# A change to a kernel

A Trainium2 kernel in Tile. Each change is traced through the code before it is run; then its result is given, and at the end why.

## The inputs

From the reference program:

~~~python
D_MODEL = 2048
BATCH = 1
SEQ = 256
DEPTH = 1
DEC_BATCH = 8
DEC_SEQ = 8
PAST_LEN = 1024
PAGE_SIZE = 128
D_CONV = D_MODEL // 2
CONV_WIDTH = 3
HEAD_DIM = 64
N_HEADS = (D_MODEL // 2) // HEAD_DIM
N_KV_HEADS = N_HEADS // 4
GROUP = N_HEADS // N_KV_HEADS
D_ATTN = N_HEADS * HEAD_DIM
D_KV = N_KV_HEADS * HEAD_DIM
WINDOW = 128
NUM_BUCKETS = 32
MAX_DISTANCE = 128
D_FF = -(-8 * D_MODEL // (3 * 256)) * 256
EPS = 1e-6
SPLIT_SIZES = (D_CONV, D_CONV, D_CONV, D_ATTN, D_KV, D_KV, D_MODEL, D_MODEL)
D_IN_PROJ = 3 * D_CONV + D_ATTN + 2 * D_KV + 2 * D_MODEL
kernel_name = 'hybrid_shortconv_swa_sink_decoder_step'
_drawn_inputs = setup_inputs
def setup_inputs(seed: int = 0) -> dict:
    key = jax.random.key(seed)
    ks = jax.random.split(key, 20)
    f32 = jnp.float32
    wc = min(WINDOW, PAST_LEN)
    def nrm(k, shape, scale):
        return jax.random.normal(k, shape, f32) * scale
    return {
        'x_prompt': nrm(ks[0], (BATCH, SEQ, D_MODEL), 1.0),
        'x_sample': nrm(ks[1], (DEC_BATCH, DEC_SEQ, D_MODEL), 1.0),
        'cache_k': nrm(ks[2], (DEPTH, DEC_BATCH, wc, N_KV_HEADS, HEAD_DIM), 1.0),
        'cache_v': nrm(ks[3], (DEPTH, DEC_BATCH, wc, N_KV_HEADS, HEAD_DIM), 1.0),
        'state_conv': nrm(ks[4], (DEPTH, DEC_BATCH, CONV_WIDTH - 1, D_CONV), 1.0),
        'rel_bias': nrm(ks[5], (NUM_BUCKETS, N_HEADS), 0.5),
        'w_in': nrm(ks[6], (DEPTH, D_MODEL, D_IN_PROJ), D_MODEL ** -0.5),
        'w_conv': nrm(ks[7], (DEPTH, CONV_WIDTH, D_CONV), CONV_WIDTH ** -0.5),
        'w_conv_out': nrm(ks[8], (DEPTH, D_CONV, D_MODEL), D_CONV ** -0.5),
        'sinks': nrm(ks[9], (DEPTH, N_HEADS), 0.5),
        'w_attn_out': nrm(ks[10], (DEPTH, D_ATTN, D_MODEL), D_ATTN ** -0.5),
        'w_o': nrm(ks[11], (DEPTH, D_MODEL, D_MODEL), D_MODEL ** -0.5),
        'g_mix': 1.0 + nrm(ks[12], (DEPTH, D_MODEL), 0.02),
        'g_ffn': 1.0 + nrm(ks[13], (DEPTH, D_MODEL), 0.02),
        'w_gate': nrm(ks[14], (DEPTH, D_MODEL, D_FF), D_MODEL ** -0.5),
        'w_up': nrm(ks[15], (DEPTH, D_MODEL, D_FF), D_MODEL ** -0.5),
        'w_down': nrm(ks[16], (DEPTH, D_FF, D_MODEL), D_FF ** -0.5),
        'g_final': 1.0 + nrm(ks[17], (D_MODEL,), 0.02),
    }
def setup_inputs(seed=0):
    import zlib
    import numpy as np
    out = dict(_drawn_inputs(seed))
    spreads = {}
    factors = {'sinks': 8.0, 'g_ffn': 4.149, 'g_final': 2.825}
    for name, (base, spread) in spreads.items():
        noise = np.random.default_rng([zlib.crc32(name.encode()), seed]).standard_normal(out[name].shape)
        drawn = base * np.exp(spread * noise) if base else spread * noise
        out[name] = __import__('jax').numpy.asarray(drawn.astype(out[name].dtype))
    for name, factor in factors.items():
        out[name] = (out[name] * factor).astype(out[name].dtype)
    return out
~~~

## The kernel

This version passes the check below. Parts that the changes do not touch are left out, as marked.

~~~python
import math
from contextlib import ExitStack
import concourse.bass as bass
import concourse.tile as tile
from concourse import mybir
from concourse._compat import with_exitstack
F32 = mybir.dt.float32
F32R = mybir.dt.float32r
AF = mybir.ActivationFunctionType
ALU = mybir.AluOpType
AX = mybir.AxisListType
PSUM = bass.MemoryType.PSUM
D = 2048
TP, NB, TS = 256, 8, 8
T = TP + NB * TS
DC = 1024
NH, NKV, HD, GRP = 16, 4, 64, 4
DKV = NKV * HD
WIN = 128
NBK = 32
FF = 5632
EPS = 1e-6
NEG = -1.0e30
P = 128
KC = D // P
CW = 256
KT = 4
O_B, O_C, O_H, O_Q = 0, DC, 2 * DC, 3 * DC
O_K = O_Q + NH * HD
O_V = O_K + DKV
O_GC = O_V + DKV
O_GA = O_GC + D
EL = 384
TOK = [(0, 128), (128, 128), (256, 64)]
@with_exitstack
def hybrid_layer(ctx: ExitStack, tc: tile.TileContext, a: dict, o: list):
    nc = tc.nc
    y_p, y_s, nk_p, nv_p, ncv_p, nk_s, nv_s, ncv_s = o
    w_in = a["w_in"][0]
    w_co = a["w_conv_out"][0]
    w_ao = a["w_attn_out"][0]
    w_o = a["w_o"][0]
    w_g = a["w_gate"][0]
    w_u = a["w_up"][0]
    w_d = a["w_down"][0]
    cst = ctx.enter_context(tc.tile_pool(name="cst", bufs=1))
    wp = ctx.enter_context(tc.tile_pool(name="wp", bufs=3))
    wk = ctx.enter_context(tc.tile_pool(name="wk", bufs=2))
    acc = ctx.enter_context(tc.tile_pool(name="acc", bufs=4, space=PSUM))
    aux = ctx.enter_context(tc.tile_pool(name="aux", bufs=4, space=PSUM))
    dr = ctx.enter_context(tc.tile_pool(name="dr", bufs=1, space=bass.MemoryType.DRAM))
    def ps_acc(name):
        return acc.tile([P, 512], F32, tag="acc", name=name)
    def ps_aux(name):
        return aux.tile([P, 512], F32, tag="aux", name=name)
    uid = [0]
    def u(s):
        uid[0] += 1
        return f"{s}_{uid[0]}"
    def after(*marks):
        es = ExitStack()
        for m in marks:
            es.enter_context(tc.issue_after(m.ins))
        return es
    UL = TP + 2 + NB * (TS + 2)
    def tmp(tag, name):
        return wk.tile([P, UL], F32, tag=tag, name=u(name))
    def raw_tile():
        return wp.tile([P, KT, CW], F32, tag="wraw", name=u("wraw"), bufs=4)
    def part_tiles():
        hi = wp.tile([P, KT, CW], F32R, tag="whi", name=u("whi"), bufs=3)
        lo = wp.tile([P, KT, CW], F32R, tag="wlo", name=u("wlo"), bufs=3)
        return hi, lo
    def split_to(hi, lo, src):
        last["hi"] = nc.scalar.activation(hi, src, AF.Copy)
        last["lo"] = nc.vector.tensor_sub(lo, src, hi.bitcast(F32))
    def load_cols(w, k0, n, c0, behind=()):
        raw = raw_tile()
        nc.sync.dma_start(
            raw[:, :n, :],
            w[k0 * P:(k0 + n) * P, c0:c0 + CW].rearrange("(k p) n -> p k n", p=P),
        )
        hi, lo = part_tiles()
        with after(*behind):
            split_to(hi[:, :n, :], lo[:, :n, :], raw[:, :n, :])
        return hi, lo
    side_work = [None]
    pending = []
    last = {}
    def tick():
        if side_work[0] is not None:
            with after(*last.values()):
                next(side_work[0], None)
    def product(load, nk, xh, xl, name, tiles=None, loaded=None, before=None):
        ps = [ps_acc(u(name)) for _ in range(2)]
        k0 = 0
        for n in tiles or [min(KT, nk - k) for k in range(0, nk, KT)]:
            hi, lo = load(k0, n)
            if loaded:
                loaded()
            order = [(k, c) for k in range(n) for c in range(2)]
            if k0 + n == nk:
                order.sort(key=lambda kc: kc[1])
            for k, c in order:
                kc = k0 + k
                if before and c == 0:
                    before(kc)
                for i, (w, x) in enumerate(((hi, xh), (hi, xl), (lo, xh))):
                    last["mm"] = nc.tensor.matmul(
                        ps[c][:, :T], w[:, k, c * P:(c + 1) * P], x(kc),
                        start=(kc == 0 and i == 0), stop=(kc == nk - 1 and i == 2),
                    )
            k0 += n
            while pending:
                with after(last["lo"]):
                    pending.pop(0)()
            tick()
        return ps
    def flip(ap):
        *rest, (step, n) = ap.ap
        return bass.AP(ap.tensor, ap.offset + (n - 1) * step, [*rest, (-step, n)])
    ident = cst.tile([P, P], F32, name="ident")
    nc.gpsimd.memset(ident, 0.0)
    ident_in = nc.gpsimd.affine_select(
        out=ident, in_=ident, compare_op=ALU.not_equal, fill=1.0, base=0, pattern=[[-1, P]],
        channel_multiplier=1,
    )
    ones = cst.tile([P, P], F32, name="ones")
    nc.vector.memset(ones, 1.0)
    busy = cst.tile([P, 512], mybir.dt.bfloat16, name="busy")
    nc.vector.memset(busy, 1.0)
    vecs = cst.tile([P, 56], F32, name="vecs")
# ... lines 133 to 135 left out
    st_sb = cst.tile([P, 8, 2 * NB], F32, name="st_sb")
    sink_bc = cst.tile([P, NH], F32, name="sink_bc")
    nsink = cst.tile([P, NH], F32, name="nsink")
    sink_s = cst.tile([P, 1], F32, name="sink_s")
    bias_s = cst.tile([P, WIN + TS], F32, name="bias_s")
    blk = cst.tile([64, NB], F32, name="blk")
    rb = cst.tile([P, T], F32, name="rb")
    rbsq = cst.tile([P, T], F32, name="rbsq")
    rbq = cst.tile([P, T], F32, name="rbq")
    def rstd_of(ss, shape, name, pool, out=None):
        v = pool.tile(shape, F32, tag=f"rs_v{shape[1]}", name=u(name))
        nc.vector.tensor_scalar(v, ss, 1.0 / D, EPS, op0=ALU.mult, op1=ALU.add)
        return inv_root(v, shape, name, pool, out)
    def inv_root(v, shape, name, pool, out=None):
        s = pool.tile(shape, F32, tag=f"rs_s{shape[1]}", name=u(name))
        r = pool.tile(shape, F32, tag=f"rs_r{shape[1]}", name=u(name))
        nc.scalar.activation(s, v, AF.Sqrt)
        nc.vector.reciprocal(r, s)
        nc.vector.scalar_tensor_tensor(s, r, -0.5, r, op0=ALU.mult, op1=ALU.mult)
        nc.vector.tensor_mul(s, s, v)
        out = r if out is None else out
        nc.vector.scalar_tensor_tensor(out, s, 1.5, r, op0=ALU.add, op1=ALU.mult)
        return out
    xp = ctx.enter_context(tc.tile_pool(name="xp", bufs=1))
    xh_t = xp.tile([P, KC, T], F32R, tag="xh", name="xh_t")
    xl_t = xp.tile([P, KC, T], F32R, tag="xl", name="xl_t")
    hT = xp.tile([P, KC, T], F32, name="hT")
    e_scr = dr.tile([NH, EL], F32, name="e_scr")
    def xh(kc):
        return xh_t[:, kc, :]
    def xl(kc):
        return xl_t[:, kc, :]
    def in_pair(c0, name, **kw):
        return product(lambda k0, n: load_cols(w_in, k0, n, c0), KC, xh, xl, name, **kw)
    zp = ExitStack()
    zz = zp.enter_context(tc.tile_pool(name="zz", bufs=1, side="right"))
    qs = zz.tile([P, 2, NB, GRP * TS], F32, name="qs")
    kT = zz.tile([P, 2, T], F32, name="kT")
    vT = zz.tile([P, 2, T], F32, name="vT")
    vn = [zz.tile([P, DKV], F32, name=f"vn{t}") for t in range(3)]
    sp = ExitStack()
    st = sp.enter_context(tc.tile_pool(name="st", bufs=1))
    vrow = st.tile([56, P], F32, name="vrow")
    xs = [st.tile([P, D], F32, name=f"x{t}") for t in range(3)]
    nc.vector.memset(xs[2][64:, :], 0.0)
    XB = [2, 2, 4, 4, 4]
    def x_load(i):
        cs = slice(sum(XB[:i]) * P, sum(XB[:i + 1]) * P)
        for t, (t0, tn) in enumerate(TOK):
            src = a["x_prompt"][0, t0:t0 + tn, :] if t < 2 else a["x_sample"].flatten_outer_dims()
            eng = nc.scalar if i == 0 and t == 1 else nc.sync
            eng.dma_start(xs[t][:tn, cs], src[:, cs])
# ... lines 188 to 190 left out
    for _ in range(9):
# ... lines 192 to 196 left out
    def x_prep(kc):
        pt = ps_aux(u("pt"))
        for t in range(3):
            nc.tensor.transpose(pt[:, t * P:(t + 1) * P], xs[t][:, kc * P:(kc + 1) * P], ident)
        m1 = nc.scalar.activation(xh_t[:, kc, :], pt[:, :T], AF.Copy, scale=g_mix[:, kc:kc + 1])
        m2 = nc.vector.scalar_tensor_tensor(
            xl_t[:, kc, :], pt[:, :T], g_mix[:, kc:kc + 1], xh_t[:, kc, :].bitcast(F32),
            op0=ALU.mult, op1=ALU.subtract,
        )
        mark[kc] = (m1, m2)
        nc.vector.tensor_copy(hT[:, kc, :], pt[:, :T])
    CK = 2 * DKV
    def load_kv(k0, n):
        raw = wp.tile([P, KT // 2, CK], F32, tag="wraw", name=u("wraw"), bufs=4)
        nc.sync.dma_start(
            raw[:, :n, :], w_in[k0 * P:(k0 + n) * P, O_K:O_K + CK].rearrange("(k p) n -> p k n", p=P)
        )
        hi = wp.tile([P, KT // 2, CK], F32R, tag="whi", name=u("whi"), bufs=3)
        lo = wp.tile([P, KT // 2, CK], F32R, tag="wlo", name=u("wlo"), bufs=3)
        with after(*((vecs_in,) if k0 == 0 else mark[k0])):
            split_to(hi[:, :n, :], lo[:, :n, :], raw[:, :n, :])
        return hi, lo
    def kv_product(tiles, x_after):
        ps = [ps_acc(u("kv")) for _ in range(4)]
        k0 = 0
# ... lines 222 to 234 left out
                    last["mm"] = nc.tensor.matmul(
                        ps[c][:, :T], w[:, k, c * P:(c + 1) * P], x(kc),
                        start=(kc == 0 and m == 0), stop=(kc == KC - 1 and m == 2),
                    )
# ... lines 239 to 241 left out
    srow = st.tile([2 * NB, DC], F32, name="srow")
    rel = st.tile([NBK, NH], F32, name="rel")
    oh = st.tile([NBK, WIN], F32, name="oh")
# ... lines 245 to 254 left out
    ss = st.tile([P, 3, 4], F32, name="ss")
    nc.vector.memset(ss, 0.5)
    def squares(h):
        for t, (t0, tn) in enumerate(TOK):
            junk = wk.tile([P, 512], F32, tag="junk", name=u("junk"), bufs=1)
            nc.scalar.activation(
                junk[:tn, :], xs[t][:tn, h * 512:(h + 1) * 512], AF.Square, accum_out=ss[:tn, t, h:h + 1]
            )
    def start_rest():
# ... lines 264 to 275 left out
        e_sb = st.tile([NH, EL], F32, name="e_sb")
# ... lines 277 to 292 left out
        s3 = st.tile([P, 3], F32, name="s3")
        nc.vector.tensor_reduce(s3, ss, axis=AX.X, op=ALU.add)
# ... lines 295 to 297 left out
        for t, (t0, tn) in enumerate(TOK):
            dg = st.tile([P, P], F32, name=f"dg{t}")
# ... lines 300 to 304 left out
    side_work[0] = start_rest()
    ps_kv = kv_product([1, 1] + [2] * 7, {0: (1,), 1: (2,), 3: (3,), 4: (4,)})
    for _ in side_work[0]:
# ... lines 308 to 314 left out
    yy = yp.enter_context(tc.tile_pool(name="yy", bufs=1))
    cv_h = yy.tile([P, 8, T], F32R, name="cv_h")
    cv_l = yy.tile([P, 8, T], F32R, name="cv_l")
    at_h = yy.tile([P, 8, T], F32R, name="at_h")
    at_l = yy.tile([P, 8, T], F32R, name="at_l")
    g18 = yy.tile([P, 8, 2 + 2 * NB], F32, name="g18")
    pr_p = ExitStack()
    pr = pr_p.enter_context(tc.tile_pool(name="pr", bufs=1, side="right"))
    q_sb = pr.tile([P, 8, TP], F32, name="q_sb")
    def kv_natural(t):
        t0, tn = TOK[t]
# ... lines 326 to 332 left out
        if t > 0:
            kn = zz.tile([P, DKV], F32, tag="kn", name=u("kn"), bufs=2)
# ... lines 335 to 343 left out
    def cache_shift():
        for dst, s in ((nk_s, a["cache_k"]), (nv_s, a["cache_v"])):
            with after(mark["q"]):
                nc.sync.dma_start(
                    dst[0, :, 0:WIN - TS].rearrange("b t h d -> b (t h d)"),
                    s[0, :, TS:WIN].rearrange("b t h d -> b (t h d)"),
                )
    PARTS = ((0, 0, WIN), (1, WIN, 3 * WIN))
    def bias_load(kv, gp):
        bias = pr.tile([P, 2, 2 * WIN], F32, tag="bias", name=u("bias"), bufs=2)
        nc.gpsimd.dma_start(
            bias,
            bass.AP(
                e_scr.tensor, e_scr.offset + (kv * GRP + gp * 2) * EL, [[1, P], [EL, 2], [1, 2 * WIN]]
            ),
        )
        return bias
    def prompt_scores(kv, gp, bias):
        j, par = kv // 2, kv % 2
        rows = slice(par * 64, par * 64 + 64)
        s = pr.tile([P, 2, 3 * WIN], F32, tag="s", name=u("s"), bufs=3)
# ... lines 365 to 381 left out
    def prompt_softmax(kv, gp, s):
        h0 = kv * GRP + gp * 2
        mx = wk.tile([P, 2, 2], F32, tag="mx", name=u("mx"))
        den = wk.tile([P, 2, 2], F32, tag="den", name=u("den"))
        es = wk.tile([P, 2, 2], F32, tag="es", name=u("es"))
        for i, k0, k1 in PARTS:
# ... lines 388 to 393 left out
        for i, k0, k1 in PARTS:
# ... lines 395 to 401 left out
    def prompt_norm(s, den, es):
        nc.vector.tensor_add(den, den, es)
        nc.vector.reciprocal(den, den)
        for i, k0, k1 in PARTS:
            for gi in range(2):
                nc.vector.tensor_scalar(
                    s[:, gi, k0:k1], s[:, gi, k0:k1], den[:, i, gi:gi + 1], None, op0=ALU.mult
                )
    def prompt_pt(s):
        pt = pr.tile([P, 3, 2 * WIN], F32, tag="pT", name=u("pT"), bufs=3)
        pa, pb = ps_aux(u("pp")), ps_aux(u("pp"))
        for gi in range(2):
            for kb in range(3):
                o0 = (kb % 2) * 256 + gi * WIN
                nc.tensor.transpose(
                    (pa if kb < 2 else pb)[:, o0:o0 + WIN], s[:, gi, kb * WIN:(kb + 1) * WIN], ident
                )
        nc.scalar.activation(pt[:, 0:2, :], pa.rearrange("p (b q) -> p b q", b=2), AF.Copy)
        nc.vector.tensor_copy(pt[:, 2, :], pb[:, 0:256])
        return pt
# ... lines 422 to 431 left out
        src = po.rearrange("p (b g q) -> p g b q", b=2, g=2)
# ... lines 433 to 438 left out
        units = [(j * 2 + par, gp) for j in range(2) for gp in range(2) for par in range(2)]
# ... lines 440 to 460 left out
    def sample_attention(sm):
        def keys(b):
            ck = sm.tile([P, DKV], F32, tag="ckv", name=u("ck"), bufs=4)
            nc.gpsimd.dma_start(ck, a["cache_k"][0, b].rearrange("t h d -> t (h d)"))
            return ck
        def keys_t(b, ck):
            kf = sm.tile([P, 2, W2], F32, tag="kf", name=u("kf"), bufs=3)
            pk = ps_aux(u("pck"))
            for j in range(2):
                nc.tensor.transpose(pk[:, j * P:(j + 1) * P], ck[:, j * P:(j + 1) * P], ident)
            nc.scalar.activation(kf[:, :, 0:WIN], pk[:, 0:256].rearrange("p (j k) -> p j k", j=2), AF.Copy)
            nc.scalar.activation(kf[:, :, WIN:W2], kT[:, :, TP + b * TS:TP + (b + 1) * TS], AF.Copy)
            return kf
        s = sm.tile([P, NB, W2], F32, name="s_s")
        cks = {b: keys(b) for b in range(2)}
        yield
        ps, base, kfs = None, 0, {}
# ... lines 478 to 502 left out
        def vals(b):
            cv = sm.tile([P, DKV], F32, tag="ckv", name=u("cv"), bufs=4)
            nc.gpsimd.dma_start(cv, a["cache_v"][0, b].rearrange("t h d -> t (h d)"))
            return cv
        cvs = {b: vals(b) for b in range(4)}
        mx = wk.tile([P, NB], F32, tag="smx", name="smx")
        den = wk.tile([P, NB], F32, tag="sden", name="sden")
        es = wk.tile([P, NB], F32, tag="ses", name="ses")
        nc.vector.tensor_reduce(mx, s, axis=AX.X, op=ALU.max)
# ... lines 512 to 524 left out
        pn = sm.tile([P, NB, TS], F32, name="pnew")
        nc.vector.tensor_copy(pn, s[:, :, WIN:W2])
        yield
        ptw = sm.tile([P, NB * P], F32, name="ptw")
# ... lines 529 to 535 left out
        pns = sm.tile([64, P], F32, name="pns")
        nc.vector.tensor_copy(pns, pp[:64, 0:P])
        ptn = sm.tile([64, NB, P], F32, name="ptn")
# ... lines 539 to 574 left out
    def kv_work():
        for t in range(3):
            kv_natural(t)
            yield
        cache_shift()
        yield
    def attention():
        yield from prompt_attention()
        pr_p.close()
        with tc.tile_pool(name="sm", bufs=1, side="right") as sm:
            yield from sample_attention(sm)
    def load_q(j, gp):
        def load(k0, n):
            raw = raw_tile()
            for two in range(2):
                c0 = O_Q + j * 512 + two * 256 + gp * P
                mark["q"] = nc.sync.dma_start(
                    raw[:, :n, two * P:(two + 1) * P],
                    w_in[k0 * P:(k0 + n) * P, c0:c0 + P].rearrange("(k p) n -> p k n", p=P),
                )
            hi, lo = part_tiles()
            for g in range(2):
                src = raw[:, :n, :].rearrange("p k (two g d) -> p k two g d", two=2, g=2)[:, :, :, g]
                dst = [
                    w[:, :n, g * P:(g + 1) * P].rearrange("p k (two d) -> p k two d", two=2) for w in (hi, lo)
                ]
                split_to(dst[0], dst[1], src)
            return hi, lo
        return load
    def q_out(j, gp, ps):
        for c in range(2):
            g = gp * 2 + c
            nc.vector.tensor_mul(q_sb[:, j * 4 + g, :], ps[c][:, :TP], rbq[:, :TP])
            nc.vector.tensor_mul(
                qs[:, j, :, g * TS:(g + 1) * TS], ps[c][:, TP:T].rearrange("p (b t) -> p b t", b=NB),
                rbq[:, TP:T].rearrange("p (b t) -> p b t", b=NB),
            )
    side_work[0] = kv_work()
# ... lines 613 to 616 left out
    side_work[0] = attention()
    for cp in range(4):
        c_sb = []
        ps = in_pair(O_C + cp * CW, "C")
        for c in range(2):
            t = tmp("ta", "csb")
            nc.vector.tensor_mul(t[:, :T], ps[c][:, :T], rbsq)
            c_sb.append(t)
        ps = in_pair(O_H + cp * CW, "H")
        conv = []
        for c in range(2):
            ch = cp * 2 + c
            ue = tmp("tb", "ue")
            us = ue[:, TP + 2:UL].rearrange("p (b t) -> p b t", b=NB)
            nc.gpsimd.memset(ue[:, 0:2], 0.0)
            nc.gpsimd.tensor_copy(us[:, :, 0:2], st_sb[:, ch, :].rearrange("p (b j) -> p b j", b=NB))
            nc.vector.tensor_mul(ue[:, 2:TP + 2], ps[c][:, :TP], c_sb[c][:, :TP])
            nc.vector.tensor_mul(
                us[:, :, 2:], ps[c][:, TP:T].rearrange("p (b t) -> p b t", b=NB),
                c_sb[c][:, TP:T].rearrange("p (b t) -> p b t", b=NB),
            )
            nc.gpsimd.tensor_copy(g18[:, ch, 0:2], ue[:, TP:TP + 2])
            nc.gpsimd.tensor_copy(g18[:, ch, 2:].rearrange("p (b j) -> p b j", b=NB), us[:, :, TS:])
            cv = tmp("tc", "cv")
            n = UL - 2
            nc.scalar.activation(cv[:, :n], ue[:, 0:n], AF.Copy, scale=wcv[:, ch:ch + 1])
            for jj in (1, 2):
                nc.vector.scalar_tensor_tensor(
                    cv[:, :n], ue[:, jj:jj + n], wcv[:, jj * 8 + ch:jj * 8 + ch + 1], cv[:, :n],
                    op0=ALU.mult, op1=ALU.add,
                )
            cs = cv[:, TP + 2:UL].rearrange("p (b t) -> p b t", b=NB)[:, :, 0:TS]
            nc.gpsimd.tensor_tensor(cv[:, :TP], cv[:, :TP], rb[:, :TP], op=ALU.mult)
            nc.gpsimd.tensor_tensor(cs, cs, rb[:, TP:T].rearrange("p (b t) -> p b t", b=NB), op=ALU.mult)
            conv.append((cv, cs))
        ps = in_pair(O_B + cp * CW, "B")
        for c in range(2):
            ch = cp * 2 + c
            cv, cs = conv[c]
            t = tmp("td", "bc")
            nc.vector.tensor_mul(t[:, :TP], ps[c][:, :TP], cv[:, :TP])
            nc.vector.tensor_mul(
                t[:, TP:T].rearrange("p (b t) -> p b t", b=NB),
                ps[c][:, TP:T].rearrange("p (b t) -> p b t", b=NB), cs,
            )
            split_to(cv_h[:, ch, :], cv_l[:, ch, :], t[:, :T])
    left = sum(1 for _ in side_work[0])
    assert left == 0, left
    side_work[0] = None
    zp.close()
    mp_ = ExitStack()
    mm = mp_.enter_context(tc.tile_pool(name="mm", bufs=1, side="right"))
    m_h = mm.tile([P, KC, T], F32R, name="m_h")
    m_l = mm.tile([P, KC, T], F32R, name="m_l")
    n18 = mm.tile([2 + 2 * NB, DC], F32, name="n18")
    def conv_state():
        for h in range(2):
            pg = ps_aux(u("pg"))
            for i in range(4):
                nc.tensor.transpose(pg[:18, i * P:(i + 1) * P], g18[:, h * 4 + i, :], ident)
            nc.vector.tensor_copy(n18[:, h * 512:(h + 1) * 512], pg[:18, :])
            yield
        nc.gpsimd.dma_start(ncv_p[0, 0], n18[0:2, :])
        nc.gpsimd.dma_start(ncv_s[0].rearrange("b j d -> (b j) d"), n18[2:18, :])
        yield
    side_work[0] = conv_state()
    def load_ao(c0):
        def load(k0, n):
            j = k0 // KT
            raw = raw_tile()
            for par in range(2):
                r0 = (2 * j + par) * GRP * HD
                nc.sync.dma_start(
                    raw[par * 64:(par + 1) * 64, :, :],
                    w_ao[r0:r0 + GRP * HD, c0:c0 + CW].rearrange("(g d) n -> d g n", d=HD),
                )
            hi, lo = part_tiles()
            split_to(hi, lo, raw)
            return hi, lo
        return load
    for mp in range(8):
        c0 = mp * CW
        sg = {}
        for nm, off, tag in (("gc", O_GC, "ta"), ("ga", O_GA, "tb")):
            ps = in_pair(off + c0, nm)
            for c in range(2):
                t = tmp(tag, nm)[:, :T]
                nc.vector.tensor_mul(t, ps[c][:, :T], rb)
                nc.scalar.activation(t, t, AF.Sigmoid)
                sg[nm, c] = t
        ps = product(
            lambda k0, n: load_cols(w_co, k0, n, c0), 8,
            lambda k: cv_h[:, k, :], lambda k: cv_l[:, k, :], "yc",
        )
        for c in range(2):
            nc.vector.tensor_mul(sg["gc", c], ps[c][:, :T], sg["gc", c])
        ps = product(
            load_ao(c0), 8, lambda k: at_h[:, k, :], lambda k: at_l[:, k, :], "ya",
        )
        for c in range(2):
            t = sg["ga", c]
            nc.vector.tensor_mul(t, ps[c][:, :T], t)
            nc.vector.tensor_add(t, t, sg["gc", c])
            split_to(m_h[:, mp * 2 + c, :], m_l[:, mp * 2 + c, :], t)
    yp.close()
    hp = ctx.enter_context(tc.tile_pool(name="hp", bufs=1))
    hacc = hp.tile([P, T], F32, name="hacc")
    rb2 = hp.tile([P, T], F32, name="rb2")
    hh_t = xp.tile([P, KC, T], F32R, tag="xh", name="hh_t")
    hl_t = xp.tile([P, KC, T], F32R, tag="xl", name="hl_t")
    for mp in range(8):
        c0 = mp * CW
        ps = product(
            lambda k0, n: load_cols(w_o, k0, n, c0), KC,
            lambda k: m_h[:, k, :], lambda k: m_l[:, k, :], "wo",
        )
        for c in range(2):
            k = mp * 2 + c
            nc.vector.tensor_add(hT[:, k, :], ps[c][:, :T], hT[:, k, :])
            nc.scalar.activation(hh_t[:, k, :], hT[:, k, :], AF.Copy, scale=g_ffn[:, k:k + 1])
            nc.vector.scalar_tensor_tensor(
                hl_t[:, k, :], hT[:, k, :], g_ffn[:, k:k + 1], hh_t[:, k, :].bitcast(F32),
                op0=ALU.mult, op1=ALU.subtract,
            )
            if k == 0:
                nc.gpsimd.tensor_tensor(hacc, hT[:, k, :], hT[:, k, :], op=ALU.mult)
            else:
                t = tmp("tc", "sq")[:, :T]
                nc.gpsimd.tensor_tensor(t, hT[:, k, :], hT[:, k, :], op=ALU.mult)
                nc.gpsimd.tensor_tensor(hacc, hacc, t, op=ALU.add)
    mp_.close()
    fp = ctx.enter_context(tc.tile_pool(name="fp", bufs=1))
    op = ctx.enter_context(tc.tile_pool(name="op", bufs=1))
    FH = (24, 20)
    for half in range(2):
        f0 = 0 if half == 0 else FH[0]
        nf = FH[half]
        a_h = fp.tile([P, FH[0], T], F32R, tag="ah", name=u("a_h"))
        a_l = fp.tile([P, FH[0], T], F32R, tag="al", name=u("a_l"))
        for fpair in range(nf // 2):
            c0 = (f0 + fpair * 2) * P
            psg = product(
                lambda k0, n: load_cols(w_g, k0, n, c0), KC,
                lambda k: hh_t[:, k, :], lambda k: hl_t[:, k, :], "fg",
            )
            if half == 0 and fpair == 0:
                pss = ps_aux("pss2")
                nc.tensor.matmul(pss[:, :T], ones, hacc, start=True, stop=True)
                rstd_of(pss[:, :T], [P, T], "r2", hp, out=rb2)
            gs = []
            for c in range(2):
                t, t2 = tmp("ta", "gs")[:, :T], tmp("tb", "sg")[:, :T]
                nc.vector.tensor_mul(t, psg[c][:, :T], rb2)
                nc.scalar.activation(t2, t, AF.Sigmoid)
                nc.vector.tensor_mul(t, t, t2)
                nc.vector.tensor_mul(t, t, rb2)
                gs.append(t)
            psu = product(
                lambda k0, n: load_cols(w_u, k0, n, c0), KC,
                lambda k: hh_t[:, k, :], lambda k: hl_t[:, k, :], "fu",
            )
            for c in range(2):
                nc.vector.tensor_mul(gs[c], psu[c][:, :T], gs[c])
                split_to(a_h[:, fpair * 2 + c, :], a_l[:, fpair * 2 + c, :], gs[c])
        if half == 1:
            ya = xp.tile([P, 2, D], F32, tag="xh", name="ya")
            yb = xp.tile([P, 2, D], F32, tag="xl", name="yb")
            y_sb = [ya[:, 0, :], ya[:, 1, :], yb[:, 0, :]]
            gfb = yb[:, 1, :]
            nc.gpsimd.dma_start(gfb, a["g_final"].partition_broadcast(P))
            ssf = op.tile([P, 3, KC], F32, name="ssf")
            nc.vector.memset(ssf, 1.0)
            s15 = op.tile([P, 3], F32, name="s15")
            def y_part(k, pt):
                for t, (t0, tn) in enumerate(TOK):
                    ks = slice(k * P, (k + 1) * P)
                    nc.vector.tensor_mul(y_sb[t][:tn, ks], pt[:tn, t * P:(t + 1) * P], gfb[:tn, ks])
            warm = op.tile([P, 1], F32, name="warm")
            nc.scalar.activation(warm, ones[:, 0:1], AF.Sqrt)
        for mp in range(8):
            c0 = mp * CW
            ps = product(
                lambda k0, n: load_cols(w_d, f0 + k0, n, c0), nf,
                lambda k: a_h[:, k, :], lambda k: a_l[:, k, :], "dn",
            )
            for c in range(2):
                k = mp * 2 + c
                nc.vector.tensor_add(hT[:, k, :], hT[:, k, :], ps[c][:, :T])
            if half == 1:
                pc = [ps_aux(u("fa")) for _ in range(2)]
                for c in range(2):
                    k = mp * 2 + c
                    for t, (t0, tn) in enumerate(TOK):
                        nc.tensor.transpose(pc[c][:tn, t * P:(t + 1) * P], hT[:, k, t0:t0 + tn], ident)
                for c in range(2):
                    k = mp * 2 + c
                    for t, (t0, tn) in enumerate(TOK):
                        jk = tmp("td", "jk")
                        nc.scalar.activation(
                            jk[:tn, :P], pc[c][:tn, t * P:(t + 1) * P], AF.Square,
                            accum_out=ssf[:tn, t, k:k + 1],
                        )
                    if k == KC - 2:
                        nc.vector.tensor_reduce(s15, ssf[:, :, 0:KC - 1], axis=AX.X, op=ALU.add)
                        nc.vector.tensor_scalar(s15, s15, 1.0 / D, EPS, op0=ALU.mult, op1=ALU.add)
                    if mp < 7:
                        y_part(k, pc[c])
    vf = op.tile([P, 3], F32, name="vf")
    nc.vector.scalar_tensor_tensor(vf, ssf[:, :, KC - 1], 1.0 / D, s15, op0=ALU.mult, op1=ALU.add)
    rf = inv_root(vf, [P, 3], "rf", op)
    for t, (t0, tn) in enumerate(TOK):
        dst = y_p[0, t0:t0 + tn, :] if t < 2 else y_s.flatten_outer_dims()
        r = rf[:tn, t:t + 1]
        e0 = (KC - 2) * P
        cuts = (0, 384, 1024, e0) if t == 0 else (0, 1024, e0)
        for i, (a0, a1) in enumerate(zip(cuts[:-1], cuts[1:])):
            y = y_sb[t][:tn, a0:a1]
            if i % 2 == 0:
                nc.vector.tensor_scalar(y, y, r, None, op0=ALU.mult)
            else:
                nc.scalar.activation(y, y, AF.Copy, scale=r)
            if a1 < e0:
                nc.sync.dma_start(dst[:, a0:a1], y)
        for c in range(2):
            ks = slice(e0 + c * P, e0 + (c + 1) * P)
            nc.vector.scalar_tensor_tensor(
                y_sb[t][:tn, ks], pc[c][:tn, t * P:(t + 1) * P], r, gfb[:tn, ks], op0=ALU.mult, op1=ALU.mult
            )
        nc.sync.dma_start(dst[:, 1024:D], y_sb[t][:tn, 1024:D])
_INS = ['x_prompt', 'x_sample', 'cache_k', 'cache_v', 'state_conv', 'rel_bias', 'w_in', 'w_conv',
        'w_conv_out', 'sinks', 'w_attn_out', 'w_o', 'g_mix', 'g_ffn', 'w_gate', 'w_up', 'w_down', 'g_final']
_OUTS = [(1, TP, D), (NB, TS, D), (1, 1, WIN, NKV, HD), (1, 1, WIN, NKV, HD), (1, 1, 2, DC),
         (1, NB, WIN, NKV, HD), (1, NB, WIN, NKV, HD), (1, NB, 2, DC)]
def _bucket(dist):
    half = NBK // 2
    if dist < half:
        return dist
    return min(half + int(math.log(dist / half) / math.log(WIN / half) * (NBK - half)), NBK - 1)
def kernel(**inputs):
    import numpy as _np
    import concourse.bacc as _bacc
    import concourse.tile as _tile
    from concourse import mybir as _mybir
    from concourse.bass_utils import run_bass_kernel_spmd as _run
    onehot = _np.zeros((NBK, WIN), _np.float32)
    for c in range(WIN):
        onehot[_bucket(c), c] = 1.0
    block = _np.zeros((64, NB), _np.float32)
    for r in range(64):
        block[r, r // TS] = 1.0
    nc = _bacc.Bacc("TRN2", target_bir_lowering=False, num_devices=1)
    arrays, args, outs = {}, {}, []
    for name, v in [(n, inputs[n]) for n in _INS] + [("c_onehot", onehot), ("c_block", block)]:
        v = _np.ascontiguousarray(v)
        arrays[f"in_{name}_dram"] = v
        args[name] = nc.dram_tensor(f"in_{name}_dram", v.shape, _mybir.dt.from_np(v.dtype), kind="ExternalInput").ap()
    for i, shape in enumerate(_OUTS):
        outs.append(nc.dram_tensor(f"out_{i}_dram", shape, F32, kind="ExternalOutput").ap())
    with _tile.TileContext(nc) as tc:
        hybrid_layer(tc, args, outs)
    r = _run(nc, [arrays], core_ids=[0])
    return tuple(r.results[0][f"out_{i}_dram"] for i in range(len(_OUTS)))
~~~

## The check

Each version is built for the chip and then run in the instruction-level simulator with its race detector on. The run must end, and the outputs must be finite and agree with the reference within bounds. A version can fail by a data race, a semaphore race, a deadlock, NaN or inf, wrong values, a read of memory that it has not written, or a refusal by the build. The simulator fills memory that was never written with NaN and refuses most reads of bytes that still belong to an earlier tile. Tile gives a tile its slot at its first write; tiles of one tag take their slots in the order in which the code first writes them, while other ready work may be reordered; a deadlock over slots is found when the kernel is built.

## Change 1, to the kernel above

~~~diff
--- before.py
+++ after.py
@@ -32,6 +32,10 @@
 O_GA = O_GC + D
 EL = 384
 TOK = [(0, 128), (128, 128), (256, 64)]
+PIECES = (16, 16, 12)
+KP = 2
+SW = 512
+SUMS = ("T1", "T3", "T2", "T4")
 @with_exitstack
 def hybrid_layer(ctx: ExitStack, tc: tile.TileContext, a: dict, o: list):
     nc = tc.nc
@@ -42,7 +46,7 @@
     w_o = a["w_o"][0]
     w_g = a["w_gate"][0]
     w_u = a["w_up"][0]
-    w_d = a["w_down"][0]
+    w_d = {n: a["w_down"][i] for i, n in enumerate(("B11", "B12", "B21", "B22"))}
     cst = ctx.enter_context(tc.tile_pool(name="cst", bufs=1))
     wp = ctx.enter_context(tc.tile_pool(name="wp", bufs=3))
     wk = ctx.enter_context(tc.tile_pool(name="wk", bufs=2))
@@ -80,6 +84,7 @@
             raw[:, :n, :],
             w[k0 * P:(k0 + n) * P, c0:c0 + CW].rearrange("(k p) n -> p k n", p=P),
         )
+        last["raw"] = raw
         hi, lo = part_tiles()
         with after(*behind):
             split_to(hi[:, :n, :], lo[:, :n, :], raw[:, :n, :])
@@ -89,7 +94,7 @@
     last = {}
     def tick():
         if side_work[0] is not None:
-            with after(*last.values()):
+            with after(*(last[k] for k in ("hi", "lo", "mm") if k in last)):
                 next(side_work[0], None)
     def product(load, nk, xh, xl, name, tiles=None, loaded=None, before=None):
         ps = [ps_acc(u(name)) for _ in range(2)]
@@ -119,6 +124,45 @@
     def flip(ap):
         *rest, (step, n) = ap.ap
         return bass.AP(ap.tensor, ap.offset + (n - 1) * step, [*rest, (-step, n)])
+    NP_ = FF // P // (2 * KP)
+    w_s = {
+        (n, g, i): dr.tile([P, KP * SW], F32, name=f"{n}_{g}_{i}")
+        for n in SUMS for g in range(2) for i in range(NP_)
+    }
+    pace = cst.tile([1, 2], F32, name="pace")
+    def flat(ap):
+        return ap.rearrange("p n -> (p n)").rearrange("(a b) -> a b", b=2048)
+    def block(n, g, i):
+        return w_s[n, g, i] if n in SUMS else w_d[n][g, i]
+    def sum_steps():
+        units = []
+        k0 = 0
+        for nf in PIECES:
+            n = nf // (2 * KP)
+            units += [(g, i) for g in range(2) for i in range(k0, k0 + n)]
+            k0 += n
+        stages = []
+        for dst, first, second in (
+            ("T1", "B11", "B12"), ("T3", "B22", "B12"), ("T2", "T1", "B22"), ("T4", "T2", "B21"),
+        ):
+            stages += [(dst, first, False), (dst, second, True)]
+        for s in range(len(units) + len(stages) - 1):
+            for x in reversed(range(len(stages))):
+                if 0 <= s - x < len(units):
+                    g, i = units[s - x]
+                    yield stages[x], g, i
+    sums = sum_steps()
+    def sum_step():
+        step = next(sums, None)
+        if step is None:
+            return
+        (dst, src, add), g, i = step
+        p = nc.gpsimd.tensor_copy(pace, last["raw"][0:1, 0, 0:2])
+        with after(p):
+            if add:
+                nc.gpsimd.dma_start(flat(block(dst, g, i)), flat(block(src, g, i)), accum_op=ALU.add, max_dma_last_dim=8192)
+            else:
+                nc.gpsimd.dma_start(flat(block(dst, g, i)), flat(block(src, g, i)))
     ident = cst.tile([P, P], F32, name="ident")
     nc.gpsimd.memset(ident, 0.0)
     ident_in = nc.gpsimd.affine_select(
@@ -679,7 +723,17 @@
         nc.gpsimd.dma_start(ncv_p[0, 0], n18[0:2, :])
         nc.gpsimd.dma_start(ncv_s[0].rearrange("b j d -> (b j) d"), n18[2:18, :])
         yield
-    side_work[0] = conv_state()
+    def gate_work():
+        yield from conv_state()
+        while True:
+            sum_step()
+            yield
+    def sum_work():
+        while True:
+            sum_step()
+            yield
+            yield
+    side_work[0] = gate_work()
     def load_ao(c0):
         def load(k0, n):
             j = k0 // KT
@@ -722,8 +776,19 @@
     hp = ctx.enter_context(tc.tile_pool(name="hp", bufs=1))
     hacc = hp.tile([P, T], F32, name="hacc")
     rb2 = hp.tile([P, T], F32, name="rb2")
+    hr = hp.tile([P, 2, D], F32, name="hr")
+    hs = hp.tile([P, D], F32, name="hs")
+    nc.gpsimd.memset(hs[64:, :], 0.0)
     hh_t = xp.tile([P, KC, T], F32R, tag="xh", name="hh_t")
     hl_t = xp.tile([P, KC, T], F32R, tag="xl", name="hl_t")
+    side_work[0] = sum_work()
+    def h_rows(k):
+        ks = slice(k * P, (k + 1) * P)
+        pt = ps_aux(u("hr"))
+        for t, (t0, tn) in enumerate(TOK):
+            nc.tensor.transpose(pt[:tn, t * P:(t + 1) * P], hT[:, k, t0:t0 + tn], ident)
+        nc.scalar.activation(hr[:, :, ks], pt[:, 0:TP].rearrange("p (t n) -> p t n", t=2), AF.Copy)
+        nc.scalar.activation(hs[:64, ks], pt[:64, TP:TP + P], AF.Copy)
     for mp in range(8):
         c0 = mp * CW
         ps = product(
@@ -744,22 +809,120 @@
                 t = tmp("tc", "sq")[:, :T]
                 nc.gpsimd.tensor_tensor(t, hT[:, k, :], hT[:, k, :], op=ALU.mult)
                 nc.gpsimd.tensor_tensor(hacc, hacc, t, op=ALU.add)
+            pending.append(lambda k=k: h_rows(k))
     mp_.close()
     fp = ctx.enter_context(tc.tile_pool(name="fp", bufs=1))
     op = ctx.enter_context(tc.tile_pool(name="op", bufs=1))
-    FH = (24, 20)
-    for half in range(2):
-        f0 = 0 if half == 0 else FH[0]
-        nf = FH[half]
-        a_h = fp.tile([P, FH[0], T], F32R, tag="ah", name=u("a_h"))
-        a_l = fp.tile([P, FH[0], T], F32R, tag="al", name=u("a_l"))
+    NK = max(PIECES) // 2
+    a_h = fp.tile([P, 7, NK, P], F32R, name="a_h")
+    a_l = fp.tile([P, 5, NK, P], F32R, name="a_l")
+    sf = fp.tile([P, 8, P], F32, name="sf")
+    xf = fp.tile([P, 3, 64], F32, name="xf")
+    A_OF = {"P1": 0, "P2": 1, "Q4": 2, "Q5": 3, "P6": 4, "P7": 5, "Q3": 6}
+    def staging():
+        t = xp.tile([P, KC * T], F32R, tag="hT", name="stage")
+        sa = t[:, 0:3 * NK * P].rearrange("p (v k n) -> p v k n", v=3, k=NK)
+        al2 = t[:, 3 * NK * P:5 * NK * P].rearrange("p (v k n) -> p v k n", v=2, k=NK)
+        return sa, al2
+    made = []
+    def a_parts(kk):
+        sa, al2 = made[0]
+        nc.vector.tensor_sub(sf[:, 3, :], sf[:, 7, :], sf[:, 2, :])
+        nc.vector.tensor_sub(sf[:, 5, :], sf[:, 0, :], sf[:, 7, :])
+        nc.vector.tensor_sub(sf[:, 4, :], sf[:, 3, :], sf[:, 0, :])
+        nc.vector.tensor_add(sf[:, 6, :], sf[:, 1, :], sf[:, 4, :])
+        nc.vector.tensor_sub(xf[:, 2, :], xf[:, 1, :], xf[:, 0, :])
+        nc.scalar.activation(a_h[:, :, kk, :], sf[:, 0:7, :], AF.Copy)
+        nc.vector.tensor_sub(a_l[:, :, kk, :], sf[:, 0:5, :], a_h[:, 0:5, kk, :].bitcast(F32))
+        nc.vector.tensor_sub(al2[:, :, kk, :], sf[:, 5:7, :], a_h[:, 5:7, kk, :].bitcast(F32))
+        nc.scalar.activation(sa[:, :, kk, 0:64], xf, AF.Copy)
+        nc.vector.tensor_sub(sa[:, :, kk, 64:P], xf, sa[:, :, kk, 0:64].bitcast(F32))
+    def a_store(c, ps, g):
+        dst = sf[:, 0:8:7, :] if c == 0 else sf[:, 1:3, :]
+        nc.vector.tensor_mul(
+            dst, ps[:, 0:TP].rearrange("p (t n) -> p t n", t=2), g[:, 0:TP].rearrange("p (t n) -> p t n", t=2)
+        )
+        nc.vector.tensor_mul(xf[:, c, :], ps[:, TP:T], g[:, TP:T])
+    def load_rows(name, g, i):
+        raw = wp.tile([P, KP, SW], F32, tag="wraw", name=u("wraw"), bufs=4)
+        nc.sync.dma_start(raw, block(name, g, i).rearrange("p (k n) -> p k n", k=KP))
+        last["raw"] = raw
+        hi = wp.tile([P, KP, SW], F32R, tag="whi", name=u("whi"), bufs=3)
+        lo = wp.tile([P, KP, SW], F32R, tag="wlo", name=u("wlo"), bufs=3)
+        split_to(hi, lo, raw)
+        return hi, lo
+    ORDER = (
+        ("P2", "B21", 1, "a"), ("P1", "B11", 0, "a"), ("P6", "T2", None, None), ("Q5", "T1", None, None),
+        ("P7", "T3", 0, "b"), ("Q3", "B22", 2, "b"), ("Q4", "T4", None, None),
+    )
+    usum = fp.tile([P, SW], F32, name="usum")
+    def merge(prod, b, n1, n2):
+        add, sub = nc.vector.tensor_add, nc.vector.tensor_sub
+        if prod == "P2":
+            add(hr[:, 0, n1], hr[:, 0, n1], b)
+        elif prod == "P1":
+            nc.scalar.activation(usum, b, AF.Copy)
+            add(hr[:, 0, n1], hr[:, 0, n1], usum)
+        elif prod == "P6":
+            add(usum, usum, b)
+            sub(hr[:, 0, n2], hr[:, 0, n2], usum)
+        elif prod == "Q5":
+            add(hr[:, :, n2], hr[:, :, n2], b.unsqueeze(1).to_broadcast([P, 2, SW]))
+        elif prod == "P7":
+            add(usum, usum, b)
+            sub(hr[:, 1, n2], hr[:, 1, n2], usum)
+            add(hr[:, 1, n1], hr[:, 1, n1], usum)
+        elif prod == "Q3":
+            add(hr[:, 0, n2], hr[:, 0, n2], b)
+        else:
+            add(hr[:, 1, n1], hr[:, 1, n1], b)
+    def down(g, k0, nk, done):
+        sa, al2 = made[0]
+        samp = {"a": ps_aux(u("na")), "b": ps_aux(u("nb"))}
+        n1 = slice(g * 2 * SW, (g * 2 + 1) * SW)
+        n2 = slice((g * 2 + 1) * SW, (g * 2 + 2) * SW)
+        seen = set()
+        for prod, name, xv, side in ORDER:
+            b, v = ps_acc(u(prod)), A_OF[prod]
+            for i in range(nk // KP):
+                hi, lo = load_rows(name, g, k0 // KP + i)
+                for j in range(KP):
+                    kk = i * KP + j
+                    first, end = kk == 0, kk == nk - 1
+                    xh_, xl_ = a_h[:, v, kk, :], a_l[:, v, kk, :] if v < 5 else al2[:, v - 5, kk, :]
+                    for m, (x, w) in enumerate(((xh_, hi), (xl_, hi), (xh_, lo))):
+                        last["mm"] = nc.tensor.matmul(
+                            b, x, w[:, j, :],
+                            start=(first and m == 0), stop=(end and m == 2),
+                        )
+                    if xv is not None:
+                        for m, w in enumerate((hi, lo)):
+                            last["mm"] = nc.tensor.matmul(
+                                samp[side], sa[:, xv, kk, :], w[:, j, :],
+                                start=(first and m == 0 and side not in seen),
+                                stop=(end and m == 1 and name in ("B11", "B22")),
+                            )
+                while pending:
+                    with after(last["lo"]):
+                        pending.pop(0)()
+                tick()
+            if xv is not None:
+                seen.add(side)
+            merge(prod, b, n1, n2)
+            if prod in ("P1", "Q3"):
+                ns = n1 if prod == "P1" else n2
+                nc.vector.tensor_add(hs[:, ns], hs[:, ns], samp[side])
+            done(g, prod, n1, n2)
+    f0 = 0
+    for piece, nf in enumerate(PIECES):
         for fpair in range(nf // 2):
             c0 = (f0 + fpair * 2) * P
             psg = product(
                 lambda k0, n: load_cols(w_g, k0, n, c0), KC,
                 lambda k: hh_t[:, k, :], lambda k: hl_t[:, k, :], "fg",
             )
-            if half == 0 and fpair == 0:
+            if f0 == 0 and fpair == 0:
+                made.append(staging())
                 pss = ps_aux("pss2")
                 nc.tensor.matmul(pss[:, :T], ones, hacc, start=True, stop=True)
                 rstd_of(pss[:, :T], [P, T], "r2", hp, out=rb2)
@@ -776,73 +939,72 @@
                 lambda k: hh_t[:, k, :], lambda k: hl_t[:, k, :], "fu",
             )
             for c in range(2):
-                nc.vector.tensor_mul(gs[c], psu[c][:, :T], gs[c])
-                split_to(a_h[:, fpair * 2 + c, :], a_l[:, fpair * 2 + c, :], gs[c])
-        if half == 1:
-            ya = xp.tile([P, 2, D], F32, tag="xh", name="ya")
-            yb = xp.tile([P, 2, D], F32, tag="xl", name="yb")
-            y_sb = [ya[:, 0, :], ya[:, 1, :], yb[:, 0, :]]
-            gfb = yb[:, 1, :]
+                a_store(c, psu[c], gs[c])
+            a_parts(fpair)
+        final = piece == len(PIECES) - 1
+        if final:
+            gt = xp.tile([P, KC * T], F32, tag="xh", name="gt")
+            gfb = gt[:, 0:D]
+            hb = gt[:64, D:2 * D]
             nc.gpsimd.dma_start(gfb, a["g_final"].partition_broadcast(P))
-            ssf = op.tile([P, 3, KC], F32, name="ssf")
+            ssf = op.tile([P, 3, 4], F32, name="ssf")
             nc.vector.memset(ssf, 1.0)
-            s15 = op.tile([P, 3], F32, name="s15")
-            def y_part(k, pt):
-                for t, (t0, tn) in enumerate(TOK):
-                    ks = slice(k * P, (k + 1) * P)
-                    nc.vector.tensor_mul(y_sb[t][:tn, ks], pt[:tn, t * P:(t + 1) * P], gfb[:tn, ks])
             warm = op.tile([P, 1], F32, name="warm")
             nc.scalar.activation(warm, ones[:, 0:1], AF.Sqrt)
-        for mp in range(8):
-            c0 = mp * CW
-            ps = product(
-                lambda k0, n: load_cols(w_d, f0 + k0, n, c0), nf,
-                lambda k: a_h[:, k, :], lambda k: a_l[:, k, :], "dn",
-            )
-            for c in range(2):
-                k = mp * 2 + c
-                nc.vector.tensor_add(hT[:, k, :], hT[:, k, :], ps[c][:, :T])
-            if half == 1:
-                pc = [ps_aux(u("fa")) for _ in range(2)]
-                for c in range(2):
-                    k = mp * 2 + c
-                    for t, (t0, tn) in enumerate(TOK):
-                        nc.tensor.transpose(pc[c][:tn, t * P:(t + 1) * P], hT[:, k, t0:t0 + tn], ident)
-                for c in range(2):
-                    k = mp * 2 + c
-                    for t, (t0, tn) in enumerate(TOK):
-                        jk = tmp("td", "jk")
-                        nc.scalar.activation(
-                            jk[:tn, :P], pc[c][:tn, t * P:(t + 1) * P], AF.Square,
-                            accum_out=ssf[:tn, t, k:k + 1],
-                        )
-                    if k == KC - 2:
-                        nc.vector.tensor_reduce(s15, ssf[:, :, 0:KC - 1], axis=AX.X, op=ALU.add)
-                        nc.vector.tensor_scalar(s15, s15, 1.0 / D, EPS, op0=ALU.mult, op1=ALU.add)
-                    if mp < 7:
-                        y_part(k, pc[c])
-    vf = op.tile([P, 3], F32, name="vf")
-    nc.vector.scalar_tensor_tensor(vf, ssf[:, :, KC - 1], 1.0 / D, s15, op0=ALU.mult, op1=ALU.add)
-    rf = inv_root(vf, [P, 3], "rf", op)
-    for t, (t0, tn) in enumerate(TOK):
-        dst = y_p[0, t0:t0 + tn, :] if t < 2 else y_s.flatten_outer_dims()
-        r = rf[:tn, t:t + 1]
-        e0 = (KC - 2) * P
-        cuts = (0, 384, 1024, e0) if t == 0 else (0, 1024, e0)
-        for i, (a0, a1) in enumerate(zip(cuts[:-1], cuts[1:])):
-            y = y_sb[t][:tn, a0:a1]
-            if i % 2 == 0:
-                nc.vector.tensor_scalar(y, y, r, None, op0=ALU.mult)
-            else:
-                nc.scalar.activation(y, y, AF.Copy, scale=r)
-            if a1 < e0:
-                nc.sync.dma_start(dst[:, a0:a1], y)
-        for c in range(2):
-            ks = slice(e0 + c * P, e0 + (c + 1) * P)
-            nc.vector.scalar_tensor_tensor(
-                y_sb[t][:tn, ks], pc[c][:tn, t * P:(t + 1) * P], r, gfb[:tn, ks], op0=ALU.mult, op1=ALU.mult
-            )
-        nc.sync.dma_start(dst[:, 1024:D], y_sb[t][:tn, 1024:D])
+        def square(src, dst):
+            jk = wk.tile([P, 512], F32, tag="junk", name=u("jk"), bufs=1)
+            nc.scalar.activation(jk[:src.shape[0], :], src, AF.Square, accum_out=dst)
+        def scaled(y, ns):
+            nc.vector.tensor_mul(y[:, ns], y[:, ns], gfb[:y.shape[0], ns])
+        def done(g, prod, n1, n2):
+            if not final:
+                return
+            t, ns = {"P1": (0, n1), "P7": (1, n2), "Q3": (0, n2), "Q4": (1, n1)}.get(prod, (None, None))
+            if t is not None:
+                c = ns.start // SW
+                square(hr[:, t, ns], ssf[:, t, c:c + 1])
+                if (g, prod) != (1, "Q4"):
+                    scaled(hr[:, t, :], ns)
+            if prod in ("P1", "Q3"):
+                c = ns.start // SW
+                nc.sync.dma_start(hb[:, ns], hs[64:, ns])
+                nc.vector.tensor_add(hs[:64, ns], hs[:64, ns], hb[:, ns])
+                square(hs[:64, ns], ssf[:64, 2, c:c + 1])
+                scaled(hs[:64, :], ns)
+            if (g, prod) == (1, "Q3"):
+                finish(0, hr[:, 0, :], y_p[0, 0:P, :], P)
+                finish(2, hs[:64, :], y_s.flatten_outer_dims(), 64)
+        def root(t):
+            s1 = op.tile([P, 1], F32, tag="s1", name=u("s1"), bufs=3)
+            v1 = op.tile([P, 1], F32, tag="v1", name=u("v1"), bufs=3)
+            nc.vector.tensor_reduce(s1, ssf[:, t, :], axis=AX.X, op=ALU.add)
+            nc.vector.tensor_scalar(v1, s1, 1.0 / D, EPS, op0=ALU.mult, op1=ALU.add)
+            return v1
+        def finish(t, y, dst, n):
+            r = inv_root(root(t), [P, 1], f"rf{t}", op)[:n]
+            for i in range(2):
+                ns = slice(i * 1024, (i + 1) * 1024)
+                if i == 0:
+                    nc.vector.tensor_scalar(y[:, ns], y[:, ns], r, None, op0=ALU.mult)
+                else:
+                    nc.scalar.activation(y[:, ns], y[:, ns], AF.Copy, scale=r)
+                nc.sync.dma_start(dst[:, ns], y[:, ns])
+        side_work[0] = None
+        for g in range(2):
+            down(g, f0 // 2, nf // 2, done)
+        side_work[0] = sum_work()
+        f0 += nf
+    r = inv_root(root(1), [P, 1], "rf1", op)
+    y, dst = hr[:, 1, :], y_p[0, P:TP, :]
+    last_cols = slice(2 * SW, 3 * SW)
+    nc.vector.scalar_tensor_tensor(y[:, last_cols], y[:, last_cols], r, gfb[:, last_cols], op0=ALU.mult, op1=ALU.mult)
+    nc.scalar.activation(y[:, 0:SW], y[:, 0:SW], AF.Copy, scale=r)
+    nc.sync.dma_start(dst[:, last_cols], y[:, last_cols])
+    nc.sync.dma_start(dst[:, 0:SW], y[:, 0:SW])
+    nc.vector.tensor_scalar(y[:, SW:2 * SW], y[:, SW:2 * SW], r, None, op0=ALU.mult)
+    nc.scalar.activation(y[:, 3 * SW:D], y[:, 3 * SW:D], AF.Copy, scale=r)
+    nc.sync.dma_start(dst[:, SW:2 * SW], y[:, SW:2 * SW])
+    nc.sync.dma_start(dst[:, 3 * SW:D], y[:, 3 * SW:D])
 _INS = ['x_prompt', 'x_sample', 'cache_k', 'cache_v', 'state_conv', 'rel_bias', 'w_in', 'w_conv',
         'w_conv_out', 'sinks', 'w_attn_out', 'w_o', 'g_mix', 'g_ffn', 'w_gate', 'w_up', 'w_down', 'g_final']
 _OUTS = [(1, TP, D), (NB, TS, D), (1, 1, WIN, NKV, HD), (1, 1, WIN, NKV, HD), (1, 1, 2, DC),
@@ -866,7 +1028,9 @@
         block[r, r // TS] = 1.0
     nc = _bacc.Bacc("TRN2", target_bir_lowering=False, num_devices=1)
     arrays, args, outs = {}, {}, []
-    for name, v in [(n, inputs[n]) for n in _INS] + [("c_onehot", onehot), ("c_block", block)]:
+    w_d = _np.asarray(inputs["w_down"]).reshape(FF // P // (2 * KP), KP, 2, P, 2, 2, SW)
+    laid = {"w_down": w_d.transpose(2, 5, 4, 0, 3, 1, 6).reshape(4, 2, FF // P // (2 * KP), P, KP * SW)}
+    for name, v in [(n, laid.get(n, inputs[n])) for n in _INS] + [("c_onehot", onehot), ("c_block", block)]:
         v = _np.ascontiguousarray(v)
         arrays[f"in_{name}_dram"] = v
         args[name] = nc.dram_tensor(f"in_{name}_dram", v.shape, _mybir.dt.from_np(v.dtype), kind="ExternalInput").ap()
~~~

### Trace

1. Hunks in order:
- Constants: `PIECES`, `KP`, `SW`, `SUMS`.
- `w_d` becomes four block names over a re-laid input.
- `load_cols` records `last["raw"]`; `tick` filters its keys.
- New DRAM tiles `w_s`, new `pace`, `sum_steps`, `sum_step` (gpsimd copy and accumulating DMAs).
- `gate_work`/`sum_work` become side work.
- `hr`, `hs`, `h_rows`, queued on `pending`.
- `fp` holds `a_h`, `a_l`, `sf`, `xf`, `usum`; `staging` takes tag `hT`; `down` and `merge` replace the down projection.
- The final norm is rewritten on `hr`/`hs`, with `gt` in tag `xh`.
- The host transposes `w_down`.

2. Host layout. 5632 rows reshape to (11, 2, 2, 128) = (i, j, half, p), and columns to (g, nhalf, 512). `transpose(2, 5, 4, 0, 3, 1, 6)` gives (half, nhalf, g, i, p, j, 512), reshaped to (4, 2, 11, 128, 1024). Index 0..3 is B11, B12, B21, B22. Row chunk 2·(2i+j)+half matches `fpair` = 2i+j and c = half. In `down`, n1 for g=1 is 1024:1536 and n2 is 1536:2048. These agree.

3. Are the sums traced before they are read? 22 units × 8 stages is 176 steps. Gate ticks: 4+4+2+2 = 12 per mp, 96 in all; three go to `conv_state`, leaving 93 steps. The wo phase has 32 ticks at every other one: 16, so 109. Piece 0 has 8·8 = 64 ticks: 32, so 141. Its units 0..7 finish at s=14, after 36+56 = 92 steps. Piece 1 reaches 173; units 8..15 finish at s=22, by step 155. Piece 2 has 48 ticks, and the remaining three steps fit. Every `load_rows` of a T block is traced after its last add.

4. Order of the sums. T2 copies T1 at stage 4, after T1's add at stage 1 for the same unit; T4 copies T2 at stage 6, after stage 5. The Trainium skill's page on DMA engines says that two DMAs on one queue are not ordered, and that an accumulate beside another access of the same bytes can lose a write. Here every access names a tile of pool `dr`, so Tile puts completion waits on copy → add → next read. Accumulation needs the gpsimd queue, and `nc.gpsimd.dma_start` is used. `flat` gives 64 rows of 2048 fp32, every element named once; 2048 is also the CCE maximum. The exact meaning of `max_dma_last_dim=8192` is not shown; a row is 8192 bytes and 2048 elements.

5. Does `pace` read a lost raw slot? It reads `last["raw"][0:1, 0, 0:2]`. `load_ao` does not set that entry, so both ya ticks read the last yc raw. Only two newer raws are first written before the second ya tick, and the tag has four slots, so the slot is not wanted in between. The next `load_cols` replaces the entry. Release waits for the copy, and the copy needs an earlier sync DMA and the earlier `pace` copy, so no cycle forms. `pace` has no reader and one engine writes it. The DMA in `after(p)` is issued from the same engine as `p`.

6. Space in the FFN phase, bytes. cst about 7392 with padding. wp 16384+12288+12288 = 40960. wk about 13440 (four `tmp` tags 11008, junk 2048, small ones 384). xp 61440. hp 1280+1280+16384+8192+3840 = 30976. fp 28672+20480+4096+768+2048 = 56064. op about 352. Total 210624 against about 208 KiB, leaving about 2,200. For comparison, the gate phase of the passing code with the same base (less `pace`) holds 41536 of yy and 45056 of mm, about 209792. Unseen wk tags could add a little; the printed lines fit. While mm is still open, hp's 31 KB is smaller than yy's freed 41.5 KB.

7. `hT` to `staging`. The `hT` slot has one buffer. The last readers are `h_rows(14)` and `h_rows(15)`, flushed by `while pending` in the first tile of the first `fg` product, and gpsimd squares traced earlier. `made.append(staging())` comes after that product, so no old read follows the new write. Size: 3·8·128 + 2·8·128 = 5120 = KC·T.

8. `h_rows`: three transposes fill `pt[:, 0:256]` and `pt[:64, 256:384]`, exactly what the two ACT copies read. `k=k` binds early. All 16 chunks fill `hr` and `hs[:64]`; `hs[64:]` is memset. No unwritten read.

9. Left operands. `sf[:, 0:8:7, :]` puts A11 in 0 and A21 in 7; `sf[:, 1:3, :]` puts A12 in 1 and A22 in 2. Then sf3 = A21−A22, sf5 = A11−A21, sf4 = A21−A22−A11, sf6 = A12+sf4. Seven planes go to `a_h`, five lows to `a_l`, two to `al2`; `v - 5` indexes correctly for P7 and Q3. DVE reads one PSUM tensor per instruction; its SBUF inputs start at partition 0.

10. Are the signs right? T1 = B11+B12, T3 = B22+B12, T2 = T1+B22, T4 = T2+B21.
C12 = −(P1+P6)+Q5+Q3: the (A21−A22) terms cancel, leaving A11B12+A12B22.
P1+P6+P7 = A21B11−A22(B11+B12+B22), and Q4 adds A22·T4, so C21 = A21B11+A22B21.
C22 = Q5−(P1+P6+P7) = A21B12+A22B22.
C11 = P2+P1. All four hold, so the signs close.

11. Sample rows. Side a: x2·B21 + x1·B11. Side b: x1·(B22+B12) + (x2−x1)·B22 = x1B12+x2B22. Columns 0:64 of `sa` are the high part and 64:128 the low part, so PSUM rows 64.. hold low products, kept in `hs[64:]` and folded in by `hb`.

12. PSUM groups. Each side's bank gets `start` only in its first product (`side not in seen`), and stop at B11 or B22; `b` is another tile in another bank. One `first_mm` per bank, so the skill's PSUM page's warning about two open groups is not met. `b` and `samp` are 512 fp32, one bank each. P1's `b` is read only by ACT. aux has 4 slots, and `down` makes two tiles in it.

13. Matmul operands: stationary [128,128] F32R, moving [128,512] F32R, the column maximum. For piece 2, nk = 6, i runs 0..2 with k0//KP = 8, so blocks 8..10; the last product stops at kk = 5. Earlier pieces start at blocks 0 and 4.

14. Final norm. `gt` takes tag `xh` after the last `fu` product, the last reader of `hh_t`. Columns c = 0..3 of `ssf` are each written for t = 0, 1, 2. Squares precede `scaled`. After scaling, is a column changed again? hr[0,n1] ends at P1, hr[1,n2] at P7, hr[0,n2] at Q3, hr[1,n1] at Q4: no. `finish(0)` and `finish(2)` run after g=1's Q3, when both are complete. `hb` is filled by DMA from partitions 64.. to 0..63, and the following add has both inputs at partition 0. Row block 1's columns 1024:1536 get gain and r in one step; the other three were already scaled by gain. rs tiles are reused only after `finish` has used r.

15. One API form remains less certain: `b.unsqueeze(1).to_broadcast([P, 2, SW])`. Its shape matches `hr[:, :, n2]`, and it has one PSUM input. The left-out attention bodies lie outside the new code.

16. No fault was found. The riskiest new access is `load_rows` reading an accumulated DRAM block. It closes by the step count in 3 and by the `dr` tile dependencies in 4. Remaining doubt lies in the margin of about 2.2 KB and in builder handling of the accumulating DMA. The forecast is a pass.

Verdict before the run: it passes the check (chance of passing: 82 in 100).

### Result

The version passed the check.

## Why change 1 passed

A near version read memory that it had not written, or went out of bounds:

~~~text
RuntimeError: Attempt to read data for sbuf tensor v1_2206_16471 (id: 1933) accessed memory that's partially uninitialized
~~~

From that version to this one:

~~~diff
--- before.py
+++ after.py
@@ -975,12 +975,12 @@
                 finish(0, hr[:, 0, :], y_p[0, 0:P, :], P)
                 finish(2, hs[:64, :], y_s.flatten_outer_dims(), 64)
-        def root(t, n):
+        def root(t):
             s1 = op.tile([P, 1], F32, tag="s1", name=u("s1"), bufs=3)
             v1 = op.tile([P, 1], F32, tag="v1", name=u("v1"), bufs=3)
-            nc.vector.tensor_reduce(s1[:n], ssf[:n, t, :], axis=AX.X, op=ALU.add)
-            nc.vector.tensor_scalar(v1[:n], s1[:n], 1.0 / D, EPS, op0=ALU.mult, op1=ALU.add)
+            nc.vector.tensor_reduce(s1, ssf[:, t, :], axis=AX.X, op=ALU.add)
+            nc.vector.tensor_scalar(v1, s1, 1.0 / D, EPS, op0=ALU.mult, op1=ALU.add)
             return v1
         def finish(t, y, dst, n):
-            r = inv_root(root(t, n), [P, 1], f"rf{t}", op)[:n]
+            r = inv_root(root(t), [P, 1], f"rf{t}", op)[:n]
             for i in range(2):
                 ns = slice(i * 1024, (i + 1) * 1024)
@@ -995,5 +995,5 @@
         side_work[0] = sum_work()
         f0 += nf
-    r = inv_root(root(1, P), [P, 1], "rf1", op)
+    r = inv_root(root(1), [P, 1], "rf1", op)
     y, dst = hr[:, 1, :], y_p[0, P:TP, :]
     last_cols = slice(2 * SW, 3 * SW)
~~~

The near version broke in the sample rows' final norm, where only 64 of 128 partitions hold data. `finish(2, hs[:64, :], ..., 64)` calls `inv_root(root(t), [P, 1], ...)`. `inv_root` always works on the full tile: `nc.scalar.activation(s, v, AF.Sqrt)` and `nc.vector.tensor_mul(s, s, v)` read all of `v`; only afterwards does `[:n]` cut the result.

The near version wrote `v1[:n]`, with n = 64 for t = 2, so partitions 64 to 127 of that `v1` were never written. The message names a `v1` tile as "partially uninitialized"; the failing call is the t = 2 one, since the calls for t = 0 and t = 1 use n = 128 and write the whole tile.

The passing `root(t)` reduces `ssf[:, t, :]` and writes all 128 partitions of `s1` and `v1`. That source is itself full: `nc.vector.memset(ssf, 1.0)` covers every partition before the squares replace `ssf[:64, 2, c:c + 1]`. The unused half therefore carries 4/D + EPS, which is finite, and `[:n]` drops it.

The deciding rule comes from the check's statement and the message: each partition that an ACT or DVE instruction such as those of `inv_root` reads must have been written, even when its result is discarded. The rest holds by the product signs, the summing step count and the single `start` per sample bank.

The trace in hindsight. The forecast was right. Steps 3, 10 and 14 carried it: at most 92 and 155 steps needed against 141 and 173 issued before the first two pieces are read, the signs cancel, and each output column is final before it is squared. Step 14 counted the `ssf` columns but never asked what partitions 64 to 127 of `v1` hold for t = 2, which is where the near version failed. Step 4's `max_dma_last_dim=8192` and step 15's `to_broadcast` rested on unseen builder behaviour; the run settles that the build accepts both, and step 6's margin sufficed. Nothing about the chip is settled.

To carry over. When a tile filled for only some partitions goes to a helper that computes on its full shape, check that the remaining partitions were written, even if the caller slices the result afterwards.
